# A change to a kernel

A Trainium2 kernel in raw Bass. Each change is traced through the code before it is run; then its result is given, and at the end why.

## The inputs

From the reference program:

~~~python
D_MODEL = 1024
BATCH = 1
SEQ = 1024
DEPTH = 1
DEC_BATCH = 8
DEC_SEQ = 4
PAST_LEN = 8192
PAGE_SIZE = 128
GROUP_DIM = 64
W_A = 6 * GROUP_DIM
W_B = 4 * GROUP_DIM
W_C = 6 * GROUP_DIM
D_MIX = W_A + W_B + W_C
D_IN = 2 * W_A + W_B + 3 * W_C
CONV_A_WIDTH = 31
CONV_A_HIST = CONV_A_WIDTH - 1
POOL_WINDOWS = (2, 4, 8, 16)
POOL_GROUP = W_B // len(POOL_WINDOWS)
POOL_HIST = max(POOL_WINDOWS) - 1
CONV_C_WIDTH = 3
CONV_C_HIST = CONV_C_WIDTH - 1
N_EXPERT_GROUPS = 4
EXPERTS_PER_GROUP = 4
N_EXPERTS = N_EXPERT_GROUPS * EXPERTS_PER_GROUP
TOP_K = 2
D_EXPERT = 512
LN_EPS = 1e-5
DEEPNORM_ALPHA = (2 * DEPTH) ** 0.25
DEEPNORM_BETA = (8 * DEPTH) ** -0.25
kernel_name = 'hybrid_conv_pool_shortconv_hiermoe_step'
_drawn_inputs = setup_inputs
def setup_inputs(seed: int = 0) -> dict:
    key = jax.random.key(seed)
    ks = jax.random.split(key, 32)
    f = jnp.float32
    nrm = lambda k, shape, s: jax.random.normal(k, shape, f) * s
    L = DEPTH
    return {
        'x_prompt': nrm(ks[0], (BATCH, SEQ, D_MODEL), 1.0),
        'x_sample': nrm(ks[1], (DEC_BATCH, DEC_SEQ, D_MODEL), 1.0),
        'state_conv_a': nrm(ks[2], (L, DEC_BATCH, CONV_A_HIST, W_A), 0.5),
        'state_pool_b': nrm(ks[3], (L, DEC_BATCH, POOL_HIST, W_B), 1.0),
        'state_conv_c': nrm(ks[4], (L, DEC_BATCH, CONV_C_HIST, W_C), 0.5),
        'w_in': nrm(ks[5], (L, D_MODEL, D_IN), D_MODEL ** -0.5),
        'b_in': nrm(ks[6], (L, D_IN), 0.02),
        'conv_a_w': nrm(ks[7], (L, CONV_A_WIDTH, W_A), CONV_A_WIDTH ** -0.5),
        'conv_a_b': nrm(ks[8], (L, W_A), 0.02),
        'ln_a_g': 1.0 + nrm(ks[9], (L, W_A), 0.02),
        'ln_a_b': nrm(ks[10], (L, W_A), 0.02),
        'w_pool': nrm(ks[11], (L, len(POOL_WINDOWS), POOL_GROUP, POOL_GROUP), POOL_GROUP ** -0.5),
        'pool_scale': 1.0 + nrm(ks[12], (L, W_B), 0.1),
        'conv_c_w': nrm(ks[13], (L, CONV_C_WIDTH, W_C), CONV_C_WIDTH ** -0.5),
        'w_out': nrm(ks[14], (L, D_MIX, D_MODEL), DEEPNORM_BETA * D_MIX ** -0.5),
        'b_out': nrm(ks[15], (L, D_MODEL), 0.02),
        'ln1_g': 1.0 + nrm(ks[16], (L, D_MODEL), 0.02),
        'ln1_b': nrm(ks[17], (L, D_MODEL), 0.02),
        'w_router_group': nrm(ks[18], (L, D_MODEL, N_EXPERT_GROUPS), D_MODEL ** -0.5),
        'b_router_group': nrm(ks[19], (L, N_EXPERT_GROUPS), 0.01),
        'w_router_expert': nrm(ks[20], (L, D_MODEL, N_EXPERTS), D_MODEL ** -0.5),
        'b_router_expert': nrm(ks[21], (L, N_EXPERTS), 0.01),
        'w_gate': nrm(ks[22], (L, N_EXPERTS, D_MODEL, D_EXPERT), D_MODEL ** -0.5),
        'w_up': nrm(ks[23], (L, N_EXPERTS, D_MODEL, D_EXPERT), D_MODEL ** -0.5),
        'w_down': nrm(ks[24], (L, N_EXPERTS, D_EXPERT, D_MODEL), DEEPNORM_BETA * D_EXPERT ** -0.5),
        'ln2_g': 1.0 + nrm(ks[25], (L, D_MODEL), 0.02),
        'ln2_b': nrm(ks[26], (L, D_MODEL), 0.02),
    }
def setup_inputs(seed=0):
    import zlib
    import numpy as np
    out = dict(_drawn_inputs(seed))
    spreads = {}
    factors = {'conv_a_b': 4.577,
     'ln_a_g': 20.035,
     'ln_a_b': 41.254,
     'b_out': 11.719,
     'b_router_group': 22.072,
     'b_router_expert': 20.41,
     'ln2_g': 21.992,
     'ln2_b': 21.958,
     'pool_scale': 3.786,
     'state_conv_c': 2.714}
    for name, (base, spread) in spreads.items():
        noise = np.random.default_rng([zlib.crc32(name.encode()), seed]).standard_normal(out[name].shape)
        drawn = base * np.exp(spread * noise) if base else spread * noise
        out[name] = __import__('jax').numpy.asarray(drawn.astype(out[name].dtype))
    for name, factor in factors.items():
        out[name] = (out[name] * factor).astype(out[name].dtype)
    return out
~~~

## The kernel

This version passes the check below. Parts that the changes do not touch are left out, as marked.

~~~python
from contextlib import ExitStack
import concourse.bass as bass
from concourse import mybir
F32 = mybir.dt.float32
F32R = mybir.dt.float32r
BF16 = mybir.dt.bfloat16
I32 = mybir.dt.int32
U32 = mybir.dt.uint32
ALU = mybir.AluOpType
ACT = mybir.ActivationFunctionType
AX = mybir.AxisListType.X
ds = bass.ds
P = 128
D = 1024
SEQ, DECB, DECT = 1024, 8, 4
NS = DECB * DECT
TOK = SEQ + NS
KD = D // P
NT = (TOK + P - 1) // P
# ... lines 20 to 22 left out
CA, CB, CC = WA // P, WB // P, WC // P
# ... lines 24 to 29 left out
NE = NG * EPG
F = 512
# ... lines 32 to 35 left out
MAXT = (2 * TOK + NE * (P - 1)) // P
NTAB = MAXT + 4
# ... lines 38 to 47 left out
OFF_BC = 4 * 2 * D
# ... lines 49 to 56 left out
def build(nc, x_prompt, x_sample, st_a, st_b, st_c, w_in, b_in, conv_a_w, conv_a_b, ln_a_g, ln_a_b,
# ... lines 58 to 65 left out
    with ExitStack() as ctx:
        def sb(name, shape, dt):
            return ctx.enter_context(nc.sbuf_tensor(name, shape, dt))
        sems = {}
        def S(name):
            if name not in sems:
                sems[name] = ctx.enter_context(nc.semaphore(name))
            return sems[name]
        BIG = sb("BIG", [P, 2 * KD * TOK], F32R)
        WD = sb("WD", [P, 2 * KF * D], F32R)
        TH = sb("TH", [P, 3 * D], F32R)
        RAW = sb("RAW", [P, RAWW], F32)
        MIX = sb("MIX", [P, KD * TOK], F32)
# ... lines 79 to 85 stand in the diff
            a = col[0]
            col[0] += n
            assert col[0] <= 912
            return C[:, a:a + n]
        ident, ones = const(P), const(P)
        wpool = const(CB * P)
# ... lines 92 to 95 left out
        epsc, zc = const(1), const(1)
        def pcol(block):
            return pcB[:, block:block + 1] if isinstance(block, int) else pcB[:, ds(block, 1)]
        COL_CB, COL_G, COL_B, COL_PS, COL_CW = NCH, NCH + 3, NCH + 6, NCH + 9, NCH + 11
# ... lines 100 to 125 left out
        def mx(n):
            a = moff[0]
            moff[0] += n
            assert moff[0] <= KD * TOK
            return MIX[:, a:a + n]
        def bank(b, n=512, rows=P):
            return PS[0:rows, b, 0:n]
        def rows_of(i):
            return P if i < NT - 1 else TOK - (NT - 1) * P
# ... lines 135 to 137 left out
        mv = [wpool[:, 192 + 18 * q:194 + 18 * q] for q in range(3)]
        sd = [wpool[:, 194 + 18 * q:195 + 18 * q] for q in range(3)]
        rstd = [wpool[:, 195 + 18 * q:196 + 18 * q] for q in range(3)]
        nmr = [wpool[:, 196 + 18 * q:197 + 18 * q] for q in range(3)]
        def pairs_of(n):
            return mx(n).bitcast(BF16).rearrange("p (i w) -> p i w", w=2)
        ig, igf = (mx(P // 2).bitcast(BF16) for _ in range(2))
# ... lines 145 to 157 left out
        ntf, inc, exc, ci, ci2 = (mx(NE) for _ in range(5))
# ... lines 159 to 170 left out
        table = mx(NTAB).bitcast(U32)
        idxc = mx(1).bitcast(U32)
        gate_rows, gate_part = (mx(NT * NE).rearrange("p (i e) -> p i e", i=NT) for _ in range(2))
        gates = mx(NE * NTAB)
# ... lines 175 to 177 left out
        own_at = [mx(1) for _ in range(2)]
        own_mark = mx(1)
        epso, warm = mx(1), mx(1)
        carrier = mx(8)
        xg, yrow, hid = F2[:, 0:D], F2[:, TOK:TOK + D], F2[:, 2 * TOK:2 * TOK + F]
        x1c = [RAW[:, i * D:(i + 1) * D] for i in range(8)] + [RAW[:, OFF_BC:OFF_BC + D]]
        own_rows = [MIX[:, i * D:(i + 1) * D] for i in range(2)]
        bc_g2, bc_b2 = RAW[:, OFF_BC + D:OFF_BC + 2 * D], RAW[:, OFF_BC + 2 * D:OFF_BC + 3 * D]
# ... lines 186 to 211 left out
        def conv_steps(eng, c):
# ... lines 213 to 222 left out
            for j in range(TAPS):
                w = pcA[:, j * CA + c:j * CA + c + 1]
                ins_ = (aP[:, c, j:j + 512], aP[:, c, j + 512:j + SEQ])
                for h in range(2):
# ... lines 227 to 235 left out
                    if j == 1 and h == 1:
                        tail = mix[:, c, SEQ:]
                        eng.wait_ge(S("sample_taps"), DECT * (c + 1))
                        eng.tensor_reduce(tail.rearrange("p (b t) -> p t b", b=DECB), sample_prod, AX, ALU.add
                                          ).then_inc(S("sample_conv"), 1)
                    if j == 2 and h == 1:
                        eng.wait_ge(S("sample_conv"), 2 * c + 1)
                        eng.tensor_scalar(tail, tail, pcol(COL_CB + c), None, ALU.add).then_inc(S("sample_conv"), 1)
# ... lines 244 to 259 stand in the diff
            return (i * P + rows_of(i) - 1) // GRP
        N_U, N_C, N_BG = 2 * CA, 2 * CA + CB, 2 * CA + CB + 2 * CC
        def wait_lo(eng, e, u):
            eng.wait_ge(S("unit_lo"), 6 * e + u + 1)
        def lo_unit(eng, e, u):
            _h, l = unit_parts(u)
            eng.wait_ge(S("unit_hi"), 6 * e + u + 1)
            eng.tensor_tensor(by_row(u, l), raw_rows(u), by_row(u, unit_parts(u)[0].bitcast(F32)), ALU.subtract
# ... lines 268 to 276 left out
                return unit[u].rearrange("p (s k f) -> p k s f", s=2, k=2)
            return unit_raw(u)
        def by_row(u, part):
# ... lines 280 to 286 stand in the diff
                first, last = bounds or first_last(eng, e)
                with eng.If(first < last):
                    with eng.Fori(first, last) as t:
                        tile(t, e, False)
                tile(last, e, splits)
            if tile_bounds is not None:
# ... lines 293 to 310 stand in the diff
                    src = w[0, ds(e, 1)].rearrange("a (p k) f -> p (a k) f", p=P)[:, 2 * u:2 * u + 2, :]
                    sp.dma_start(unit[u][:, h * D:(h + 1) * D].rearrange("p (k f) -> p k f", k=2), src
                                 ).then_inc(S(f"unit_raw{u}"), 16)
            else:
                v = u - 4
                src = w_down[0, ds(e, 1), v * 2 * P:(v + 1) * 2 * P, :].rearrange("a (p k) n -> p (a k) n", k=2)
                sp.dma_start(unit_raw(u), src).then_inc(S(f"unit_raw{u}"), 16)
# ... lines 318 to 328 left out
        def _(sp):
# ... lines 330 to 332 left out
            def load_w(n, q, block_):
                src = w_in[0, :, ds(block_ * P, P)].rearrange("(k p) m -> p k m", p=P)
# ... lines 335 to 341 left out
            at = 0
# ... lines 343 to 434 left out
                        sp.dma_start(gate_dram[0:SEQ, :].rearrange("(i p) e -> p i e", p=P), gate_rows[:, 0:NT - 1, :]
                                     ).then_inc(S("gates_stored"), 16)
                        sp.dma_start(gate_dram[SEQ:TOK, :], gate_rows[0:NS, NT - 1, :]).then_inc(S("gates_stored"), 16)
# ... lines 438 to 447 stand in the diff
                    M = rows_of(i)
# ... lines 449 to 461 stand in the diff
        @block.gpsimd
        def _(pool):
# ... lines 464 to 466 left out
            own(pool.memset(ident, 0.0))
# ... lines 468 to 578 left out
            def index(t):
                pool.tensor_copy(idxc, table[:, ds(t, 1)]).then_inc(S("index_copied"), 1)
            own2(pool.memset(gate_stage, 0.0))
            def gather(t):
                pool.wait_ge(S("index_copied"), t)
                pool.wait_ge(S("gates_in"), t)
                pool.tensor_tensor(carrier[:, 0:1], epsc, epsc, ALU.add)
                gather_rows()
                gather_gates()
# ... lines 588 to 595 left out
            def keep_gates(t):
                pool.tensor_copy(gates[:, ds(t * NE, NE)], gate_stage).then_inc(S("gates_in"), 1)
# ... lines 598 to 604 left out
            pool.wait_ge(S("gate_rows_in"), 16)
            keep_gates(0)
            pool.wait_ge(S("index_copied"), 1)
            pool.wait_ge(S("xe_turned"), 1)
            pool.wait_ge(S("gates_in"), 1)
            gather_rows()
            gather_gates()
            pool.wait_ge(S("rows_in"), 32)
# ... lines 613 to 621 stand in the diff
            def own_sums(h):
                pool.indirect_dma_start(own_rows[h], None, acc_dram,
                                        bass.IndirectOffsetOnAxis(ap=own_at[h].bitcast(U32), axis=0),
                                        bounds_check=TOK - 1, oob_is_err=False).then_inc(S("own_rows_in"), 16)
            def store_own(h):
                pool.indirect_dma_start(yp, bass.IndirectOffsetOnAxis(ap=own_at[h].bitcast(U32), axis=0), own_rows[h], None,
                                        bounds_check=EARLY * P - 1, oob_is_err=False).then_inc(S("own_stored"), 16)
            def scatter(t):
                pool.tensor_copy(scat, table[:, ds(t, 1)]).then_inc(S("scatter_index"), 1)
                pool.wait_ge(S("scatter_index"), t + 1)
                pool.wait_ge(S("y_copied"), t + 2)
                pool.tensor_tensor(carrier[:, 3:4], epsc, epsc, ALU.add)
# ... lines 634 to 646 stand in the diff
                pool.wait_ge(S("y_stored"), 16 * t + 16)
                pool.tensor_tensor(carrier[:, 2:3], epsc, epsc, ALU.add).then_inc(S("sums_ready"), 1)
                pool.wait_ge(S("sums_ready"), 1)
                pool.wait_ge(S("own_index"), 2)
# ... lines 651 to 701 stand in the diff
                pool.wait_ge(S("y_stored"), 16 * t + 16)
                scatter(t)
                pool.wait_ge(S("rows_in"), 16 * t + 48)
# ... lines 705 to 711 stand in the diff
                act.wait_ge(S(f"win_raw{q}"), 16 * ((n - q) // 2 + 1) if isinstance(n, int) else (n - q) * 8 + 16)
                act.activation(win[:, q, 0], wraw[q].rearrange("p (k m) -> p k m", k=KD), ACT.Copy
# ... lines 714 to 724 left out
            def evacuate(n, q, col_, func, dst_p, dst_s):
# ... lines 726 to 730 left out
                act.activation(dst_s, bank(3 * q + 2, GRP)[:, LASTP:].rearrange("p (b t) -> p b t", b=DECB),
                               func, bias=b).then_inc(S("projected"), 1)
# ... lines 733 to 802 left out
            def pool_outs(g):
                for c in range(CB):
                    misc_ready(act, f"p{c}{g}")
                    act.activation(mix[:, CA + c, g * GRP:(g + 1) * GRP], bank(MB[f"p{c}{g}"], GRP), ACT.Copy,
                                   scale=pcol(COL_PS + c)).then_inc(S("pool_out"), 1)
# ... lines 808 to 903 left out
            def xe_hi(t):
                act.wait_ge(S("xe_turned"), t + 1)
                act.activation(xe[:, 0], PS[:, 2:4, :].rearrange("p b (k m) -> p (b k) m", k=4), ACT.Copy
                               ).then_inc(S("xe_hi"), 1)
            for h, sem in enumerate(("half_turned", "xe_turned")):
                act.wait_ge(S(sem), 1)
                act.activation(xe[:, 0, 4 * h:4 * h + 4], bank(2 + h).rearrange("p (k m) -> p k m", k=4), ACT.Copy
                               ).then_inc(S("half_hi" if h == 0 else "xe_hi"), 1)
            def y_copy(t, e):
                act.wait_ge(S("unit_used"), 6 * t + 6)
                act.wait_ge(S("y_stored"), 16 * t + 16)
                act.wait_ge(S("gates_in"), t + 1)
# ... lines 916 to 931 stand in the diff
                    for u in (0, 1):
                        act.wait_ge(S("unit_used"), 6 * t + u + 1)
                        hi_unit(e + 1, u)
                he_hi(t, 0)
                silu(t, 1)
                xe_hi(t + 1)
                he_hi(t, 1)
# ... lines 939 to 947 left out
            def silu(t, h):
                if h == 0:
                    act.wait_ge(S("first_half"), t + 1)
                else:
                    act.wait_ge(S("unit_used"), 6 * t + 4)
                act.activation(hid[:, h * 256:(h + 1) * 256], bank(h)[:, 0:256], ACT.Silu).then_inc(S("silu_done"), 1)
            def he_hi(t, h):
                act.wait_ge(S("hid_turned"), 2 * t + h + 1)
                act.activation(he[:, 0, 2 * h:2 * h + 2, :],
                               bank(4)[:, h * 256:(h + 1) * 256].rearrange("p (k m) -> p k m", k=2), ACT.Copy
# ... lines 958 to 1010 stand in the diff
            for c in range(CB):
                for h in range(2):
# ... lines 1013 to 1082 left out
            def stats(i, r, sem):
                q, M = i % 2, r.shape[0]
                for h in range(2):
                    dve.bn_stats(bn[q][0:M, h], r[:, h * 512:(h + 1) * 512]).then_inc(S("bn_steps" + sem), 1)
                dve.wait_ge(S("bn_steps" + sem), 2 * (i + 1))
                dve.bn_aggr(mv[q][0:M], bn[q][0:M].rearrange("p h s -> p (h s)")).then_inc(S("stats" + sem), 1)
# ... lines 1089 to 1091 left out
                dve.reciprocal(rstd[q][0:M], sd[q][0:M]).then_inc(S("norm" + sem), 1)
                dve.wait_ge(S("norm" + sem), 2 * i + 1)
                dve.scalar_tensor_tensor(nmr[q][0:M], mv[q][0:M, 0:1], -1.0, rstd[q][0:M], ALU.mult, ALU.mult
                                         ).then_inc(S("norm" + sem), 1)
# ... lines 1096 to 1225 left out
            def xe_lo(t):
                dve.wait_ge(S("xe_hi"), t + 1)
                dve.tensor_tensor(xe[:, 1], PS[:, 2:4, :].rearrange("p b (k m) -> p (b k) m", k=4),
                                  xe[:, 0].bitcast(F32), ALU.subtract).then_inc(S("xe_lo"), 1)
            for h, sem in enumerate(("half_hi", "xe_hi")):
                dve.wait_ge(S(sem), 1)
                ins = dve.tensor_tensor(xe[:, 1, 4 * h:4 * h + 4], bank(2 + h).rearrange("p (k m) -> p k m", k=4),
                                        xe[:, 0, 4 * h:4 * h + 4].bitcast(F32), ALU.subtract)
            ins.then_inc(S("xe_lo"), 1)
            dve.wait_ge(S("table_sum"), 1)
# ... lines 1236 to 1241 stand in the diff
            dve.tensor_copy(idxc, table[:, 1:2]).then_inc(S("index_copied"), 1)
            for u in range(1, 6):
# ... lines 1244 to 1276 stand in the diff
                dve.tensor_copy(own_mark, epsc)
                dve.bn_aggr(mv[2], bn[2].rearrange("p h s -> p (h s)")).then_inc(S("own_stats"), 1)
            def own_scales(j):
                dve.wait_ge(S("own_dev"), j + 1)
                dve.reciprocal(rstd[2], sd[2]).then_inc(S("own_scales"), 1)
                dve.wait_ge(S("own_scales"), 2 * j + 1)
                dve.tensor_scalar(nmr[2], mv[2][:, 0:1], rstd[2], -1.0, ALU.mult, ALU.mult
                                  ).then_inc(S("own_scales"), 1)
            def hidden(t, h):
                dve.wait_ge(S("silu_done"), 2 * t + h + 1)
                v = hid[:, h * 256:(h + 1) * 256]
                dve.tensor_tensor(v, v, bank(h)[:, 256:512], ALU.mult).then_inc(S("hidden"), 1)
            def he_lo(t, h):
                dve.wait_ge(S("he_hi"), 2 * t + h + 1)
                dve.tensor_tensor(he[:, 1, 2 * h:2 * h + 2, :],
                                  bank(4)[:, h * 256:(h + 1) * 256].rearrange("p (k m) -> p k m", k=2),
                                  he[:, 0, 2 * h:2 * h + 2, :].bitcast(F32), ALU.subtract).then_inc(S("he_lo"), 1)
            def tile(t, e, last):
                hidden(t, 0)
                if last:
                    lo_unit(dve, e + 1, 0)
                he_lo(t, 0)
                hidden(t, 1)
                if last:
                    lo_unit(dve, e + 1, 1)
                he_lo(t, 1)
                xe_lo(t + 1)
# ... lines 1304 to 1373 stand in the diff
                return pe.transpose(out, in_, ident[0:n, 0:n])
            spin = C[:, 0:2 * P].bitcast(BF16)
            def keep_warm(n, b):
                for _ in range(n):
                    pe.matmul(bank(b), spin[:, 2 * P:3 * P], spin, start=True, stop=True, skip_group_check=True)
# ... lines 1379 to 1572 left out
            for i in range(NT - 1):
                n = NT - 1 - i
                pe.matmul(rk.rearrange("p (i e) -> p i e", i=NT)[:, i + 1:, :], TRI[:, 1, :],
                          Mb[:, i:i + 1, :].to_broadcast((P, n, NE)), start=False, stop=(i == NT - 2),
                          skip_group_check=True)
# ... lines 1578 to 1589 left out
            def turn_xe(t):
                pe.wait_ge(S("rows_in"), 16 * t + 16)
                for c in range(KD):
                    mm = turn(bank(2 + c // 4)[:, (c % 4) * P:(c % 4 + 1) * P], xg[:, c:D:KD], P)
                mm.then_inc(S("xe_turned"), 1)
# ... lines 1595 to 1605 left out
            bounds = first_last(pe, 0)
# ... lines 1607 to 1613 left out
            def tile(t, e, last, added=None):
# ... lines 1615 to 1637 left out
                for c in range(KF):
# ... lines 1639 to 1642 left out
                    if c % 2 == 1:
                        mm.then_inc(S("unit_used"), 1)
                    if c == 0:
                        pe.wait_ge(S("hidden"), 2 * t + 2)
                        turn_hid(1)
                    if c == 1:
                        pe.wait_ge(S("he_lo"), 2 * t + 2)
# ... lines 1650 to 1669 stand in the diff
        "ln2_g", "ln2_b"]
_OUTS = [(1, SEQ, D), (DECB, DECT, D), (1, 1, HA, WA), (1, DECB, HA, WA), (1, 1, HB, WB), (1, DECB, HB, WB),
         (1, 1, HC, WC), (1, DECB, HC, WC)]
# ... lines 1673 to 1688 left out
~~~

## The check

Each version is built for the chip and then run in the instruction-level simulator with its race detector on. The run must end, and the outputs must be finite and agree with the reference within bounds. A version can fail by a data race, a semaphore race, a deadlock, NaN or inf, wrong values, a read of memory that it has not written, or a refusal by the build. The simulator fills memory that was never written with NaN and refuses most reads of bytes that still belong to an earlier tile. The race detector takes semaphore waits and drains, with what follows from them, as order. Queue order serves between TensorE's matmuls and transposes, except in the row-tile case below; on another engine it does not order a compute instruction's write after an earlier compute instruction's read, whatever the distance. It also counts as data races, when nothing orders them, two engines on one PSUM bank and 32-partition quadrant, reads included; two matmuls from different row tiles of one tiling mode into one bank and quadrant; and two Pool instructions in which different Q7 cores both read or both write the same 16 partitions, the cores being counted from each operand's start partition. A wait on an engine's compute instruction covers its earlier compute instructions. Most reads of SBUF or PSUM bytes last written under another tensor's name are refused, padding included.

## Change 1, to the kernel above

~~~diff
--- before.py
+++ after.py
@@ -79,7 +79,7 @@
         F2 = sb("F2", [P, 4 * TOK], F32)
         C = sb("C", [P, 912], F32)
         TRI = sb("TRI", [P, 2, P], BF16)
-        NTI = sb("NTI", [P, 2 * NE], I32)
+        NTI = sb("NTI", [P, 2 * NE + 1], I32)
         PS = ctx.enter_context(nc.psum_tensor("PS", [P, 8, 512], F32))
         col = [0]
         def const(n):
@@ -244,16 +244,43 @@
         def out_bank(i, h):
             return ((3, 7), (0, 1))[i % 2][h]
         EARLY = 6
-        NORMS = list(range(EARLY)) + [NT] + list(range(EARLY, NT))
+        LATE = list(range(EARLY, NT))
+        NORMS = list(range(EARLY)) + [NT] + LATE
+        OWN0 = EARLY
+        POOL_SCALES = (0, 2)
+        SCALED = [k for k in range(NT + 1) if k not in POOL_SCALES]
         def norm_rows(k):
             return P if NORMS[k] == NT else rows_of(NORMS[k])
         def norm_row(k):
             return (own_rows[0] if NORMS[k] == NT else x1c[NORMS[k]])[0:norm_rows(k)]
+        def halves(a):
+            return a.rearrange("p (b n) -> p b n", b=2)
+        LATE_BANKS = [slice(4, 8, 3), slice(0, 2), slice(5, 7)]
+        def late_sum(j):
+            return PS[0:rows_of(LATE[j]), LATE_BANKS[j], :]
         def normed(k):
-            return PS[0:norm_rows(k), 2:4, :].rearrange("p b n -> p (b n)")
+            if k > OWN0:
+                return late_sum(k - OWN0 - 1)
+            if k in POOL_SCALES:
+                return halves(norm_row(k))
+            b = 0 if k in (4, 6) else 2
+            return PS[0:norm_rows(k), b:b + 2, :]
+        def norm_source(k):
+            return late_sum(k - OWN0 - 1) if k > OWN0 else halves(norm_row(k))
+        def bank_parts(k):
+            return (slice(0, 1), slice(1, 2)) if k == OWN0 + 1 else (slice(0, 2),)
+        def scaled_before(k):
+            return SCALED.index(k) + 1
         own_gate = mx(1)
         y_sum = PS[:, 5:7, :].rearrange("p b n -> p (b n)")
         own_normed = PS[:, 2:4, :].rearrange("p b n -> p (b n)")
+        late_col, late_mark = mx(1), mx(1)
+        late_hot = [MIX[:, 2 * D + j * P:2 * D + (j + 1) * P] for j in range(len(LATE))]
+        tbn = [wpool[:, 18 * q:18 * q + 12].rearrange("p (h s) -> p h s", h=2) for q in range(4)]
+        tmv = [wpool[:, 18 * q + 12:18 * q + 14] for q in range(4)]
+        tsd = [wpool[:, 18 * q + 14:18 * q + 15] for q in range(4)]
+        trstd = [wpool[:, 18 * q + 15:18 * q + 16] for q in range(4)]
+        tnmr = [wpool[:, 18 * q + 16:18 * q + 17] for q in range(4)]
         def x_bank(i):
             return 2 + 2 * (i % 3)
         def group_of(i):
@@ -280,7 +307,7 @@
             return part.rearrange("p k (s f) -> p k s f", s=2) if u < 4 else part
         def first_last(eng, e):
             return [eng.value_load(NTI[0:1, ds(e + h * NE, 1)], min_val=0, max_val=MAXT - 1) for h in range(2)]
-        def expert_tiles(eng, tile_bounds, tile, last_first, last_second, last_alone, last_further, last_norms):
+        def expert_tiles(eng, tile_bounds, tile, last_first, last_second, last_alone):
             if tile_bounds is None:
                 eng.wait_ge(S("counts_ready"), 2)
             def one(e, splits, bounds=None):
@@ -293,18 +320,18 @@
                 one(0, True, tile_bounds)
             with eng.Fori(0 if tile_bounds is None else 1, NE - 1) as e:
                 one(e, True)
+            eng.wait_ge(S("table_ready"), 2)
             first, last = first_last(eng, NE - 1)
-            last_first(first)
-            with eng.If(last < first + 1):
-                last_alone(first)
+            tail = eng.value_load(NTI[0:1, 2 * NE:2 * NE + 1], min_val=0, max_val=MAXT - 1)
+            with eng.If(first < tail):
+                with eng.Fori(first, tail) as t:
+                    tile(t, NE - 1, False)
+            last_first(tail)
+            with eng.If(last < tail + 1):
+                last_alone(tail)
             with eng.Else():
-                last_second(nc.s_assert_within(first + 1, 1, MAXT - 1, skip_runtime_bounds_check_because=
-                                               "first + 1 is at most the expert's last tile"))
-                with eng.If(first + 1 < last):
-                    with eng.Fori(1, last - first) as j:
-                        last_further(nc.s_assert_within(first + 1 + j, 1, MAXT - 1, skip_runtime_bounds_check_because=
-                                                        "first + 1 + j is at most the expert's last tile"), j)
-            last_norms(last)
+                last_second(nc.s_assert_within(tail + 1, 1, MAXT - 1, skip_runtime_bounds_check_because=
+                                               "tail + 1 is the expert's last tile"))
         def load_unit(sp, e, u):
             if u < 4:
                 for h, w in enumerate((w_gate, w_up)):
@@ -438,10 +465,10 @@
             load_expert(1)
             with sp.Fori(2, NE) as e:
                 load_expert(e)
-            for u in range(6):
-                wait_lo(sp, NE - 1, u)
             sp.dma_start(bc_g2, ln2_g[0:1, :].to_broadcast((P, D))).then_inc(S("ln2_rows"), 16)
             sp.dma_start(bc_b2, ln2_b[0:1, :].to_broadcast((P, D))).then_inc(S("ln2_rows"), 16)
+            for u in range(3):
+                wait_lo(sp, NE - 1, u)
             sp.wait_ge(S("sums_ready"), 1)
             def load_sums(tiles):
                 for i in tiles:
@@ -449,13 +476,14 @@
                     sp.dma_start(x1c[i][0:M], acc_dram[i * P:i * P + M, :]).then_inc(S(f"tile_loaded{i}"), 16)
             load_sums(range(EARLY))
             for k, i in enumerate(NORMS):
-                if k == EARLY:
-                    sp.wait_ge(S("last_summed"), 1)
-                    load_sums(range(EARLY, NT))
                 if i < NT:
                     sp.wait_ge(S("out_ready"), k + 1)
                     sp.dma_start(ys if i == NT - 1 else yp[i * P:(i + 1) * P, :], x1c[i][0:rows_of(i)]
                                  ).then_inc(S("early_stored" if i < EARLY else "stored"), 16)
+                if k == 0:
+                    wait_lo(sp, NE - 1, 3)
+                    sp.wait_ge(S("sums_ready"), 2)
+                    load_sums(LATE)
             sp.wait_ge(S("early_stored"), 16 * EARLY)
             sp.wait_ge(S("stored"), 16 * (NT - EARLY))
             sp.wait_ge(S("own_stored"), 32)
@@ -613,9 +641,16 @@
             pool.wait_ge(S("gate_rows_in"), 32)
             keep_gates(1)
             index(2)
+            def scale_rows(k):
+                r = norm_row(k)
+                pool.wait_ge(S("out_normed"), k + 1)
+                pool.tensor_tensor(r, r, bc_g2, ALU.mult).then_inc(S("pool_scaled"), 1)
             def add_shift(k):
                 M, r = norm_rows(k), norm_row(k)
-                pool.wait_ge(S("out_scaled"), k + 1)
+                if k in POOL_SCALES:
+                    pool.wait_ge(S("pool_scaled"), POOL_SCALES.index(k) + 1)
+                else:
+                    pool.wait_ge(S("out_scaled"), scaled_before(k))
                 pool.tensor_tensor(r, r, bc_b2[0:M], ALU.add).then_inc(S("out_ready"), 1)
             def own_index(t, h):
                 pool.tensor_copy(own_at[h].bitcast(U32), table[:, ds(t, 1)]).then_inc(S("own_index"), 1)
@@ -634,13 +669,6 @@
                 pool.indirect_dma_start(acc_dram, bass.IndirectOffsetOnAxis(ap=scat, axis=0), yrow, None,
                                         bounds_check=TOK - 1, oob_is_err=False, compute_op=ALU.add
                                         ).then_inc(S("y_stored"), 16)
-            def next_rows(t):
-                pool.wait_ge(S("xe_turned"), t + 2)
-                gather(t + 2)
-                pool.wait_ge(S("rows_in"), 16 * t + 48)
-                pool.wait_ge(S("gate_rows_in"), 16 * t + 48)
-                keep_gates(t + 2)
-                index(t + 3)
             def last_first(t):
                 own_index(t, 0)
                 own_index(t + 1, 1)
@@ -651,51 +679,33 @@
                 wait_lo(pool, NE - 1, 4)
                 own_sums(0)
                 own_sums(1)
-                next_rows(t)
                 pool.wait_ge(S("ln2_rows"), 32)
                 pool.wait_ge(S("own_rows_in"), 32)
                 for i in range(EARLY):
                     pool.wait_ge(S(f"tile_loaded{i}"), 32)
-                scatter(t)
+            def early_rows(first, end):
+                for k in range(first, end):
+                    if k in POOL_SCALES:
+                        scale_rows(k)
+                    add_shift(k)
+            def own_rows_out():
+                pool.wait_ge(S("early_stored"), 16 * EARLY)
+                pool.wait_ge(S("out_ready"), OWN0 + 1)
+                store_own(0)
             def last_second(t):
-                for k in range(EARLY - 2):
-                    add_shift(k)
+                scatter(t - 1)
+                early_rows(0, 2)
                 pool.wait_ge(S("y_stored"), 16 * t + 16)
-                pool.tensor_tensor(carrier[:, 7:8], epsc, epsc, ALU.add)
-                scatter(t)
-                for k in range(EARLY - 2, EARLY + 1):
-                    add_shift(k)
-                pool.wait_ge(S("early_stored"), 16 * EARLY)
-                pool.wait_ge(S("out_ready"), EARLY + 1)
-                store_own(0)
-                pool.wait_ge(S("own_scaled"), 1)
-                pool.tensor_tensor(own_rows[1], own_rows[1], bc_b2, ALU.add).then_inc(S("own_ready"), 1)
+                pool.tensor_tensor(carrier[:, 7:8], epsc, epsc, ALU.add).then_inc(S("sums_ready"), 1)
+                early_rows(2, OWN0 + 1)
+                own_rows_out()
                 pool.wait_ge(S("own_ready"), 1)
                 store_own(1)
             def last_alone(t):
-                for k in range(EARLY + 1):
-                    add_shift(k)
-                pool.wait_ge(S("early_stored"), 16 * EARLY)
-                pool.wait_ge(S("out_ready"), EARLY + 1)
-                store_own(0)
+                pool.tensor_tensor(carrier[:, 7:8], epsc, epsc, ALU.add).then_inc(S("sums_ready"), 1)
+                early_rows(0, OWN0 + 1)
+                own_rows_out()
                 store_own(1)
-            def last_further(t, j):
-                pool.wait_ge(S("own_stored"), 16 * j + 16)
-                pool.tensor_tensor(carrier[:, 4:5], epsc, epsc, ALU.add)
-                pool.tensor_copy(own_at[1].bitcast(U32), table[:, ds(t, 1)]).then_inc(S("own_index"), 1)
-                pool.wait_ge(S("own_index"), j + 2)
-                pool.wait_ge(S("y_stored"), 16 * t + 16)
-                pool.tensor_tensor(carrier[:, 2:3], epsc, epsc, ALU.add)
-                own_sums(1)
-                next_rows(t - 1)
-                pool.wait_ge(S("own_rows_in"), 16 * j + 32)
-                pool.tensor_tensor(carrier[:, 5:6], epsc, epsc, ALU.add)
-                scatter(t)
-                pool.wait_ge(S("own_ready"), j + 1)
-                pool.tensor_tensor(carrier[:, 6:7], epsc, epsc, ALU.add)
-                store_own(1)
-            def last_norms(last):
-                add_shift(EARLY + 1)
             def tile(t, e, last):
                 pool.wait_ge(S("xe_turned"), t + 2)
                 gather(t + 2)
@@ -705,7 +715,7 @@
                 pool.wait_ge(S("gate_rows_in"), 16 * t + 48)
                 keep_gates(t + 2)
                 index(t + 3)
-            expert_tiles(pool, None, tile, last_first, last_second, last_alone, last_further, last_norms)
+            expert_tiles(pool, None, tile, last_first, last_second, last_alone)
         @block.scalar
         def _(act):
             def win_hi(n, q):
@@ -916,16 +926,26 @@
                 act.activation(yrow, PS[:, 5:7, :].rearrange("p b n -> p (b n)"), ACT.Copy,
                                scale=gates[:, ds(t * NE + e, 1)]).then_inc(S("y_copied"), 1)
             def dev(k):
-                q, M = k % 2, norm_rows(k)
+                q, M = k % 4, norm_rows(k)
                 act.wait_ge(S("stats2"), k + 1)
-                act.activation(sd[q][0:M], mv[q][0:M, 1:2], ACT.Sqrt, bias=epso[0:M]).then_inc(S("stdev2"), 1)
+                act.activation(tsd[q][0:M], tmv[q][0:M, 1:2], ACT.Sqrt, bias=epso[0:M]).then_inc(S("stdev2"), 1)
             def norm(k):
-                q, M = k % 2, norm_rows(k)
+                q, M = k % 4, norm_rows(k)
                 act.wait_ge(S("norm2"), 2 * (k + 1))
-                if k >= 1:
-                    act.wait_ge(S("out_scaled"), k)
-                act.activation(normed(k), norm_row(k), ACT.Identity, bias=nmr[q][0:M], scale=rstd[q][0:M]
-                               ).then_inc(S("out_normed"), 1)
+                if k in (3, 5, 6):
+                    act.wait_ge(S("out_scaled"), scaled_before({3: 1, 5: 3, 6: 4}[k]))
+                for part in bank_parts(k):
+                    mm = act.activation(normed(k)[:, part, :], norm_source(k)[:, part, :], ACT.Identity,
+                                        bias=tnmr[q][0:M], scale=trstd[q][0:M])
+                mm.then_inc(S("out_normed"), 1)
+            def y_halves(t, e):
+                gate = gates[:, ds(t * NE + e, 1)]
+                act.wait_ge(S("unit_used"), 6 * t + 6)
+                act.wait_ge(S("y_stored"), 16 * t + 16)
+                act.wait_ge(S("gates_in"), t + 1)
+                act.activation(yrow[:, 512:], bank(6), ACT.Copy, scale=gate).then_inc(S("y_copied"), 1)
+                act.wait_ge(S("own_added"), 2)
+                act.activation(yrow[:, 0:512], bank(5), ACT.Copy, scale=gate).then_inc(S("y_copied"), 1)
             def tile(t, e, last):
                 silu(t, 0)
                 if last:
@@ -958,53 +978,43 @@
                                ).then_inc(S("he_hi"), 1)
             def last_first(t):
                 tile(t, NE - 1, None)
-                act.activation(warm, epso, ACT.Sqrt).then_inc(S("tail_warm"), 1)
+                act.activation(warm, epso, ACT.Sqrt)
                 dev(0)
                 norm(0)
                 dev(1)
                 y_copy(t, NE - 1)
                 norm(1)
                 dev(2)
+                norm(2)
             def last_second(t):
                 silu(t, 0)
-                norm(2)
                 he_hi(t, 0)
                 silu(t, 1)
+                dev(3)
+                dev(4)
                 he_hi(t, 1)
-                for k in range(3, EARLY + 1):
-                    dev(k)
-                    norm(k)
-                    if k == 4:
-                        y_copy(t, NE - 1)
+                norm(3)
+                norm(4)
+                dev(5)
+                norm(5)
+                dev(6)
+                y_halves(t, NE - 1)
+                norm(6)
                 act.wait_ge(S("own_stats"), 1)
                 act.activation(sd[2], mv[2][:, 1:2], ACT.Sqrt, bias=epso).then_inc(S("own_dev"), 1)
                 act.wait_ge(S("own_scales"), 2)
-                act.wait_ge(S("out_scaled"), EARLY + 1)
+                act.wait_ge(S("out_scaled"), scaled_before(5))
                 act.activation(own_normed, own_rows[1], ACT.Identity, bias=nmr[2], scale=rstd[2]
                                ).then_inc(S("own_normed"), 1)
-            def last_alone(t):
-                norm(2)
-                for k in range(3, EARLY + 1):
+                for k in range(OWN0 + 1, NT + 1):
                     dev(k)
                     norm(k)
-            def last_further(t, j):
-                xe_hi(t)
-                silu(t, 0)
-                he_hi(t, 0)
-                silu(t, 1)
-                he_hi(t, 1)
-                y_copy(t, NE - 1)
-                act.wait_ge(S("own_stats"), j + 1)
-                act.activation(sd[2], mv[2][:, 1:2], ACT.Sqrt, bias=epso).then_inc(S("own_dev"), 1)
-                act.wait_ge(S("own_scales"), 2 * j + 2)
-                act.activation(own_rows[1], own_rows[1], ACT.Identity, bias=nmr[2], scale=rstd[2]
-                               ).then_inc(S("own_normed"), 1)
-            def last_norms(last):
-                for k in range(EARLY + 1, NT + 1):
+            def last_alone(t):
+                for k in range(3, NT + 1):
                     dev(k)
                     norm(k)
             act.wait_ge(S("tail_eps"), 1)
-            expert_tiles(act, None, tile, last_first, last_second, last_alone, last_further, last_norms)
+            expert_tiles(act, None, tile, last_first, last_second, last_alone)
         @block.vector
         def _(dve):
             own = Tally(S("dve_setup"))
@@ -1236,6 +1246,8 @@
             do(dve.tensor_copy(tabf, bank(6, 2 * NTAB)))
             dve.scalar_tensor_tensor(table, tabf[:, 0:NTAB], padc, tabf[:, NTAB:], ALU.add, ALU.add
                                      ).then_inc(S("table_ready"), 1)
+            dve.scalar_tensor_tensor(NTI[:, 2 * NE:], inc[:, NE - 1:NE], -2.0, exc[:, NE - 1:NE], ALU.add, ALU.max
+                                     ).then_inc(S("table_ready"), 1)
             dve.wait_ge(S("table_ready"), 1)
             dve.wait_ge(S("rows_in"), 16)
             dve.wait_ge(S("gate_rows_in"), 16)
@@ -1244,33 +1256,60 @@
                 lo_unit(dve, 0, u)
             def finish(k):
                 dve.wait_ge(S("out_normed"), k + 1)
-                dve.tensor_tensor(norm_row(k), normed(k), bc_g2[0:norm_rows(k)], ALU.mult
-                                  ).then_inc(S("out_scaled"), 1)
+                for part in bank_parts(k):
+                    mm = dve.tensor_tensor(halves(norm_row(k))[:, part, :], normed(k)[:, part, :],
+                                           halves(bc_g2[0:norm_rows(k)])[:, part, :], ALU.mult)
+                mm.then_inc(S("out_scaled"), 1)
             def norm_stats(k):
-                if NORMS[k] == NT:
+                q, M = k % 4, norm_rows(k)
+                if k > OWN0:
+                    dve.wait_ge(S("late_summed"), k - OWN0)
+                elif k == OWN0:
                     dve.wait_ge(S("own_added"), 1)
                 else:
                     dve.wait_ge(S(f"tile_loaded{NORMS[k]}"), 32)
-                stats(k, norm_row(k), "2")
+                src = norm_source(k)
+                for h in range(2):
+                    dve.bn_stats(tbn[q][0:M, h], src[:, h, :]).then_inc(S("bn_steps2"), 1)
+                dve.wait_ge(S("bn_steps2"), 2 * (k + 1))
+                dve.bn_aggr(tmv[q][0:M], tbn[q][0:M].rearrange("p h s -> p (h s)")).then_inc(S("stats2"), 1)
             def norm_scales(k):
-                q, M = k % 2, norm_rows(k)
+                q, M = k % 4, norm_rows(k)
                 dve.wait_ge(S("stdev2"), k + 1)
-                dve.reciprocal(rstd[q][0:M], sd[q][0:M]).then_inc(S("norm2"), 1)
+                dve.reciprocal(trstd[q][0:M], tsd[q][0:M]).then_inc(S("norm2"), 1)
                 dve.wait_ge(S("norm2"), 2 * k + 1)
-                dve.tensor_scalar(nmr[q][0:M], mv[q][0:M, 0:1], rstd[q][0:M], -1.0, ALU.mult, ALU.mult
+                dve.tensor_scalar(tnmr[q][0:M], tmv[q][0:M, 0:1], trstd[q][0:M], -1.0, ALU.mult, ALU.mult
                                   ).then_inc(S("norm2"), 1)
-            def own_add(t, h):
-                r = own_rows[min(h, 1)]
-                dve.wait_ge(S("y_copied"), t + 2)
+            def late_one_hots(t):
+                dve.tensor_copy(late_col, table[:, ds(t, 1)]).then_inc(S("late_hot"), 1)
+                dve.wait_ge(S("late_hot"), 1)
+                for j, i in enumerate(LATE):
+                    dve.tensor_scalar(late_hot[j], ig, float(i * P), late_col, ALU.add, ALU.is_equal
+                                      ).then_inc(S("late_hot"), 1)
+            def own_gates(t, h):
                 dve.wait_ge(S("gates_in"), t + 1)
                 dve.tensor_copy(own_gate, gates[:, ds(t * NE + NE - 1, 1)]).then_inc(S("own_gate"), 1)
                 dve.wait_ge(S("own_gate"), h + 1)
-                dve.wait_ge(S("own_rows_in"), 16 * max(h, 1) + 16)
+                dve.wait_ge(S("own_rows_in"), 32)
+            def own_add(t):
+                own_gates(t, 0)
+                dve.wait_ge(S("y_copied"), t + 2)
                 dve.tensor_copy(own_mark, epsc)
-                dve.scalar_tensor_tensor(r, y_sum, own_gate, r, ALU.mult, ALU.add).then_inc(S("own_added"), 1)
+                dve.scalar_tensor_tensor(own_rows[0], y_sum, own_gate, own_rows[0], ALU.mult, ALU.add
+                                         ).then_inc(S("own_added"), 1)
+            def own_add_halves(t):
+                r = own_rows[1]
+                dve.wait_ge(S("unit_used"), 6 * t + 6)
+                dve.tensor_copy(own_mark, epsc)
+                dve.scalar_tensor_tensor(r[:, 0:512], bank(5), own_gate, r[:, 0:512], ALU.mult, ALU.add
+                                         ).then_inc(S("own_added"), 1)
+                dve.wait_ge(S("y_copied"), t + 2)
+                dve.tensor_copy(late_mark, epsc)
+                dve.scalar_tensor_tensor(r[:, 512:], bank(6), own_gate, r[:, 512:], ALU.mult, ALU.add
+                                         ).then_inc(S("own_added"), 1)
             def own_stats(j):
                 r = own_rows[1]
-                dve.wait_ge(S("own_added"), j + 2)
+                dve.wait_ge(S("own_added"), j + 3)
                 for h in range(2):
                     dve.bn_stats(bn[2][:, h], r[:, h * 512:(h + 1) * 512]).then_inc(S("own_steps"), 1)
                 dve.wait_ge(S("own_steps"), 2 * j + 2)
@@ -1304,70 +1343,76 @@
                 if last:
                     for u in (2, 3, 4, 5):
                         lo_unit(dve, e + 1, u)
+            def shift(k):
+                M, r = norm_rows(k), norm_row(k)
+                dve.wait_ge(S("out_scaled"), scaled_before(k))
+                dve.wait_ge(S("out_ready"), k)
+                dve.tensor_tensor(r, r, bc_b2[0:M], ALU.add).then_inc(S("out_ready"), 1)
             def last_first(t):
-                tile(t, NE - 1, False)
-                dve.wait_ge(S("ln2_rows"), 32)
-                norm_stats(0)
-                norm_scales(0)
-                norm_stats(1)
-                finish(0)
-                norm_scales(1)
-                norm_stats(2)
-                finish(1)
-                norm_scales(2)
-            def norms_on(first, last):
-                for k in range(first, last):
-                    norm_stats(k)
-                    finish(k - 1)
-                    norm_scales(k)
-            def last_second(t):
-                hidden(t, 0)
-                finish(2)
-                own_add(t - 1, 0)
-                he_lo(t, 0)
-                hidden(t, 1)
-                norm_stats(3)
-                he_lo(t, 1)
-                norm_scales(3)
-                norms_on(4, EARLY + 1)
-                own_add(t, 1)
-                own_stats(0)
-                finish(EARLY)
-                own_scales(0)
-                dve.wait_ge(S("own_normed"), 1)
-                dve.tensor_tensor(own_rows[1], own_normed, bc_g2, ALU.mult).then_inc(S("own_scaled"), 1)
-                dve.wait_ge(S("own_scaled"), 1)
-            def last_alone(t):
-                own_add(t, 0)
-                norms_on(3, EARLY + 1)
-                finish(EARLY)
-            def last_further(t, j):
-                xe_lo(t)
                 hidden(t, 0)
                 he_lo(t, 0)
                 hidden(t, 1)
+                dve.wait_ge(S("ln2_rows"), 32)
+                norm_stats(0)
                 he_lo(t, 1)
-                own_add(t, j + 1)
-                own_stats(j)
-                own_scales(j)
-                r = own_rows[1]
-                dve.wait_ge(S("own_normed"), j + 1)
-                dve.tensor_tensor(r, r, bc_g2, ALU.mult).then_inc(S("own_scaled"), 1)
-                dve.wait_ge(S("own_scaled"), j + 1)
-                dve.tensor_tensor(r, r, bc_b2, ALU.add).then_inc(S("own_ready"), 1)
-            def shift(k):
-                M, r = norm_rows(k), norm_row(k)
-                dve.wait_ge(S("out_scaled"), k + 1)
-                dve.wait_ge(S("out_ready"), k)
-                dve.tensor_tensor(r, r, bc_b2[0:M], ALU.add).then_inc(S("out_ready"), 1)
-            def last_norms(last):
-                norm_stats(EARLY + 1)
-                norm_scales(EARLY + 1)
-                norms_on(EARLY + 2, NT + 1)
-                finish(NT)
-                for k in range(EARLY + 2, NT + 1):
+                xe_lo(t + 1)
+                norm_scales(0)
+                norm_stats(1)
+                norm_stats(2)
+                norm_scales(1)
+                norm_stats(3)
+                norm_scales(2)
+                finish(1)
+            def last_second(t):
+                hidden(t, 0)
+                late_one_hots(t)
+                own_add(t - 1)
+                norm_stats(4)
+                he_lo(t, 0)
+                hidden(t, 1)
+                own_gates(t, 1)
+                he_lo(t, 1)
+                norm_scales(3)
+                norm_scales(4)
+                norm_stats(5)
+                finish(3)
+                norm_stats(6)
+                finish(4)
+                norm_scales(5)
+                own_add_halves(t)
+                norm_scales(6)
+                finish(5)
+                own_stats(0)
+                finish(6)
+                own_scales(0)
+                norm_stats(7)
+                dve.wait_ge(S("own_normed"), 1)
+                dve.tensor_tensor(own_rows[1], own_normed, bc_g2, ALU.mult).then_inc(S("own_scaled"), 1)
+                norm_scales(7)
+                dve.wait_ge(S("own_scaled"), 1)
+                dve.tensor_tensor(own_rows[1], own_rows[1], bc_b2, ALU.add).then_inc(S("own_ready"), 1)
+                norm_stats(8)
+                finish(7)
+                norm_scales(8)
+                norm_stats(9)
+                shift(7)
+                finish(8)
+                norm_scales(9)
+                shift(8)
+                finish(9)
+                shift(9)
+            def last_alone(t):
+                late_one_hots(t)
+                own_add(t)
+                norm_scales(3)
+                finish(3)
+                for k in range(4, NT + 1):
+                    norm_stats(k)
+                    norm_scales(k)
+                    finish(k)
+                for k in range(OWN0 + 1, NT + 1):
                     shift(k)
-            expert_tiles(dve, None, tile, last_first, last_second, last_alone, last_further, last_norms)
+            expert_tiles(dve, None, tile, last_first, last_second, last_alone)
         @block.tensor
         def _(pe):
             def turn(out, in_, n):
@@ -1650,20 +1695,30 @@
                         wait_lo(pe, e, 5)
             def last_first(t):
                 tile(t, NE - 1, False)
+            def late_sums(t, y_parts):
+                for j, i in enumerate(LATE):
+                    M, (b0, b1) = rows_of(i), ((4, 7), (0, 1), (5, 6))[j]
+                    pe.wait_ge(S(f"tile_loaded{i}"), 32)
+                    if j == 1:
+                        pe.wait_ge(S("out_scaled"), scaled_before(6))
+                    if j == 2:
+                        pe.wait_ge(S("own_added"), 2 * y_parts - 1)
+                    for h, b in enumerate((b0, b1)):
+                        pe.matmul(bank(b, rows=M), ident[0:M, 0:M], x1c[i][0:M, h * 512:(h + 1) * 512],
+                                  start=True, stop=False)
+                    if j == 0:
+                        pe.wait_ge(S("late_hot"), len(LATE) + 1)
+                        pe.wait_ge(S("y_copied"), t + y_parts + 1)
+                    for h, b in enumerate((b0, b1)):
+                        mm = pe.matmul(bank(b, rows=M), late_hot[j][:, 0:M], yrow[:, h * 512:(h + 1) * 512],
+                                       start=False, stop=True)
+                    mm.then_inc(S("late_summed"), 1)
             def last_second(t):
                 tile(t, NE - 1, None, 1)
+                late_sums(t, 2)
             def last_alone(t):
-                pass
-            def last_further(t, j):
-                pe.wait_ge(S("out_scaled"), EARLY + 1)
-                pe.wait_ge(S("own_scaled"), 1)
-                turn_xe(t)
-                tile(t, NE - 1, None, j + 1)
-            def last_norms(last):
-                pe.wait_ge(S("y_stored"), 16 * last + 32)
-                pe.matmul(bank(7, 128), TRI[:, 0, :], TRI[:, 0, :], start=True, stop=True, skip_group_check=True
-                          ).then_inc(S("last_summed"), 1)
-            expert_tiles(pe, bounds, tile, last_first, last_second, last_alone, last_further, last_norms)
+                late_sums(t, 1)
+            expert_tiles(pe, bounds, tile, last_first, last_second, last_alone)
 _INS = ["x_prompt", "x_sample", "state_conv_a", "state_pool_b", "state_conv_c", "w_in", "b_in", "conv_a_w",
         "conv_a_b", "ln_a_g", "ln_a_b", "w_pool", "pool_scale", "conv_c_w", "w_out", "b_out", "ln1_g", "ln1_b",
         "w_router_group", "b_router_group", "w_router_expert", "b_router_expert", "w_gate", "w_up", "w_down",
~~~

### Trace

1. Hunks in order.
 - `NTI` gains one column.
 - New views: `tbn/tmv/tsd/trstd/tnmr` in `wpool` columns 0 to 71, `late_hot` in MIX 2048 to 2431, `late_col`, `late_mark`, and `normed` in rows or banks 0-1, 2-3, 4+7, 5-6.
 - `expert_tiles` loads `tail` after `table_ready` 2, loops plain tiles up to `tail`, then runs `last_first(tail)` and `last_second(tail+1)` or `last_alone(tail)`. `last_further` and `last_norms` go.
 - SP: `bc_*` load earlier; LATE rows load after `sums_ready` 2.
 - Pool: scales rows 0 and 2; scatter of the last tile goes.
 - ACT: new `dev`, `norm`, `y_halves`.
 - DVE: NTI tail write, one-hots, halved adds, reordered norms.
 - PE: `late_sums`.

2. Tail bounds. `inc + -2.0` then max with `exc` gives max(last-1, first), if `last` is inc-1 as its use suggests. One tile: first = last = 5 gives tail 5, no loop, alone. Four tiles 5..8: tail 7, plain 5 and 6, `last_first(7)`, `last_second(8)`. Both `table_ready` increments are DVE's, so value 2 covers the NTI write; a wait for 1 can only be met by the first.

3. Are gathers missing after `next_rows` is removed? Plain `tile(t)` gathers t+2, so tile tail+1 was gathered at tail-1 or in the prelude. `turn_xe(tail+1)` needs `rows_in` 16*tail+32, which is there, and `gates_in` reaches tail+2. Nothing printed needs more.

4. Scatter counts. Before tile t, `y_stored` stands at 16t+16. `last_second(t)` begins with `scatter(t-1)`, bringing it to 16t+16, the value waited for before the second `sums_ready`. SP then loads LATE rows holding tile t-1. Tile t enters them by one-hot matmul, and early tokens through `own_rows`. In `last_alone`, no scatter is owed. Early rows were loaded before that scatter: Pool waits `tile_loaded` 32 and `own_rows_in` 32 first.

5. SP overwrites. x1c[0..5] is RAW 0 to 6143, units 0 to 2 at 2048 columns each, covered by `wait_lo` 0..2. x1c[6], x1c[7] are unit 3, covered by `wait_lo(sp, NE - 1, 3)`. x1c[8] and `bc_*` lie from `OFF_BC` = 8192, past four units. Where raw units 4 and 5 lie is in an omitted line; Pool's wait on unit 4 before `own_sums` fits MIX 0 to 2047, which would put unit 5 at MIX 2048. No printed line contradicts this.

6. `late_hot` over that MIX range: can DVE overwrite while its own `lo_unit` read of unit 5 is open? In `last_alone`, `late_one_hots` precedes `own_add`. But `norm_scales(2)` waited `stdev2` 3, from `dev(2)`, after ACT's `y_copy`, which waited `unit_used` 6t+6 from PE, itself past `wait_lo(pe, e, 5)`. Ordered. `late_hot` reaches 1+3 = 4, PE's `len(LATE) + 1`. The iota `ig` is bf16, exact to 127; its filling is omitted.

7. Statistics slots, q = k % 4. `norm_stats(4)` rewrites slot 0. `dev(0)` reads are covered by `stdev2`; DVE's own `tensor_scalar(0)` read is covered because `norm(0)` waited `norm2` 2 and precedes `dev(2)`, which DVE waited for. `norm_stats(5)` follows the wait for `dev(4)`, which is after `norm(1)`. `norm_stats(7)` follows `finish(3)`. The same pattern holds for 8 and 9.

8. Banks of `normed`. `norm(1)` writes banks 2-3: it waits `norm2` 4, which DVE gives after `xe_lo(t+1)`. `norm(3)` waits `out_scaled` 1 (`finish(1)`), `norm(5)` waits 2 (`finish(3)`), `norm(6)` waits 3 (`finish(4)`). `norm(4)` takes banks 0-1 after `he_hi(t,1)`, whose transpose followed `hidden` 2t+2. No open reader.

9. `y_halves` against `own_add_halves`. ACT reads bank 6 while DVE reads bank 5; `own_added` 2 lets ACT into bank 5, and `y_copied` t+2 lets DVE into bank 6. The Trainium skill's PSUM page makes even read against read in one bank and quadrant a collision; these never meet. `own_gates(t,1)` rewrites `own_gate` after `own_add` read it: `norm_stats(4)`'s `bn_steps2` 10 lies between.

10. `late_sums`, two-tile case. j=0: banks 4 and 7; PE had waited `he_lo` 2t+2, so bank 4 is free, and `y_copied` t+3 covers both halves. j=1: banks 0-1 after `out_scaled` 5, which is `finish(6)`. j=2: banks 5-6 after `own_added` 3, with ACT's reads already covered by j=0. Alone: t+2 and 1, also matching. For i=8 a K=32 product into 32 partitions is followed by a K=128 one; both start at row 0 and are not separate row tiles of one mode. `first_mm` clears quadrant 0 of each bank, then the second adds.

11. Could the cross waits lock? ACT: `dev(3)`, `dev(4)`, `he_hi`, `norm(3)`, `norm(4)`, `dev(5)`, `norm(5)`, `dev(6)`, halves, `norm(6)`. DVE gives stats 4 before `he_lo(t,0)`, scales 3 and 4 after `he_lo(t,1)`, `finish(3)`, stats 6, `finish(4)`, scales 5, halves, scales 6. Each wait is met by an earlier line on the other side. Later: `norm_stats(8)`, `finish(7)`, `norm_scales(8)` against `norm(7)`, `dev(8)`; it advances. SP blocks on `sums_ready` 2 after one store; Pool reaches it after rows 0 and 1, which need only `out_normed` 1 and `out_scaled` 1.

12. `out_ready`: Pool makes 7, then `shift(7)` waits 7, `shift(8)` 8. Two writers, ordered. `pool_scaled` 1 and 2 match rows 0 and 2. `own_rows[1]`: `own_added` 3 precedes its statistics, and `own_normed` precedes its rewrite.

13. Could a pad row of `yrow` carry NaN through a zero one-hot? `gate_stage` is memset to zero, and stale `xg` rows also go through the transposes and `xe_hi`'s reads of their results in the passing kernel.

14. Forecast: no fault found. The riskiest access is `late_sums` into banks 0-1 and 5-6, closed by `out_scaled` 5, `y_copied` and `own_added`. Omitted placements of unit 5 and the scratch start leave some doubt.

Verdict before the run: it passes the check (chance of passing: 75 in 100).

### Result

The version passed the check. It also gave the right result on a Trainium2 chip.

## Why change 1 passed

A near version failed with a data race:

~~~text
RaceCondition: Single-core race (core 0)
WRITE(MIX) without proper synchronization with prior op WRITE(MIX) which is DVE instruction #721, but this WRITE is only synchronized with DVE instructions through #720.
Prior Instruction I-3039 : DVE TensorCopy wait:S[unit_used]>=R[DVE_tmp_3036] out=[dt.float32@MIX_set+7098:[[8448, 128], [1, 1]]] in=[dt.float32@C_set+874:[[912, 128], [1, 1]]] 
Current Instruction I-3044 : DVE TensorCopy wait:S[y_copied]>=R[DVE_tmp_3041] out=[dt.float32@MIX_set+7098:[[8448, 128], [1, 1]]] in=[dt.float32@C_set+874:[[912, 128], [1, 1]]] 
~~~

From that version to this one (the hunks that bear on the fault; 3 others are left out):

~~~diff
--- before.py
+++ after.py
@@ -273,5 +275,5 @@
         y_sum = PS[:, 5:7, :].rearrange("p b n -> p (b n)")
         own_normed = PS[:, 2:4, :].rearrange("p b n -> p (b n)")
-        late_col = mx(1)
+        late_col, late_mark = mx(1), mx(1)
         late_hot = [MIX[:, 2 * D + j * P:2 * D + (j + 1) * P] for j in range(len(LATE))]
         tbn = [wpool[:, 18 * q:18 * q + 12].rearrange("p (h s) -> p h s", h=2) for q in range(4)]
@@ -1299,5 +1305,5 @@
                                          ).then_inc(S("own_added"), 1)
                 dve.wait_ge(S("y_copied"), t + 2)
-                dve.tensor_copy(own_mark, epsc)
+                dve.tensor_copy(late_mark, epsc)
                 dve.scalar_tensor_tensor(r[:, 512:], bank(6), own_gate, r[:, 512:], ALU.mult, ALU.add
                                          ).then_inc(S("own_added"), 1)
~~~

The easiest place to break is `own_add_halves`, where DVE issues two small marker copies, one behind the wait on `unit_used` and one behind the wait on `y_copied`. Here the first writes `own_mark` and the second `late_mark`, allotted by `late_col, late_mark = mx(1), mx(1)`, so no byte is written twice between those waits.

The near version wrote `own_mark` both times. Its message names exactly that pair: TensorCopy I-3039 waiting on `unit_used` and I-3044 waiting on `y_copied`, both with output `MIX_set+7098`. The later write was ordered with DVE only through #720, while the earlier copy is #721. The rule comes from the message: DVE's queue order did not count as order between two writes of one column. The `y_copied` increment that reaches t+2 comes from ACT, which waits `own_added` 2 only after its first half, so value t+2 says nothing about that copy.

`own_add` also writes `own_mark`, earlier; the `bn_steps2` wait in `norm_stats(4)` stands between it and `own_add_halves`, and `own_stats` writes it again after waiting `own_added` 3.

Three other hunks of the same step are not printed. The message names only MIX and the two copies, so it says nothing about what those hunks change.

The trace in hindsight. The forecast was right, but no step examined the marker copies, the spot where the near version failed. Step 9 came closest: it followed the bank and `own_gate` order in `own_add_halves` and passed over `own_mark` and `late_mark`. Step 1 lists `late_mark` without a later test. Steps 4, 8, 10 and 12 closed the scatter counts, banks and `out_ready` correctly.

Step 2's "max(last-1, first)" recounts correctly if `last` is inc-1 and `first` is `exc`, since inc-2 is then last-1; Steps 2, 5 and 6 rested on left-out lines (`inc`, unit 5, `ig`), and step 13 on a partial view of `yrow`. The pass settles these doubts for the inputs tested.

To carry over. When one DVE helper gains a second marker or scratch write, check that each write of the same column is separated from the previous one by a wait that covers it, since the checker did not take DVE queue order as order between the two writes.
